# A change to a kernel

A Trainium2 kernel in raw Bass. Each change is traced through the code before it is run; then its result is given, and at the end why.

## The inputs

From the reference program:

~~~python
D_MODEL = 1024
BATCH = 1
SEQ = 256
DEPTH = 2
RET_HEADS = 4
RET_QK_DIM = 128
RET_V_DIM = 256
RET_CHUNK = 128
SB_HEADS = 8
SB_HEAD_DIM = 128
SB_BLOCK = 128
D_FF = 4 * D_MODEL
ROPE_BASE = 10000.0
NORM_EPS = 1e-6
GN_EPS = 1e-5
RET_QK = RET_HEADS * RET_QK_DIM
RET_V = RET_HEADS * RET_V_DIM
SB_W = SB_HEADS * SB_HEAD_DIM
IN_SIZES = (RET_QK, RET_QK, RET_V, RET_V, SB_W, SB_W, SB_W, D_MODEL, D_MODEL)
D_IN = RET_QK * 2 + RET_V * 2 + SB_W * 3 + D_MODEL * 2
DEPTH_2 = 1
D_MIX = D_MODEL
POOL_WINDOWS = (2, 4, 8, 16)
POOL_GROUPS = len(POOL_WINDOWS)
POOL_CH = 64
POOL_WIDTH = POOL_GROUPS * POOL_CH
MAX_WIN = max(POOL_WINDOWS)
HGRN_WIDTH = D_MIX - POOL_WIDTH
HGRN_HEAD_DIM = 128
HGRN_HEADS = HGRN_WIDTH // HGRN_HEAD_DIM
CHUNK = 64
D_FF_2 = 4 * D_MODEL
RMS_EPS = 1e-5
IN_WIDTH = POOL_WIDTH + 4 * HGRN_WIDTH
_drawn_inputs = setup_inputs
def setup_inputs(seed=0):
    out = dict(first_inputs(seed))
    for name, value in second_inputs(seed + 1).items():
        if name != "x":
            out[name + "_2"] = value
    return out
def setup_inputs(seed=0):
    import zlib
    import numpy as np
    out = dict(_drawn_inputs(seed))
    spreads = {}
    factors = {'hgrn_norm_g_2': 2.67}
    for name, (base, spread) in spreads.items():
        noise = np.random.default_rng([zlib.crc32(name.encode()), seed]).standard_normal(out[name].shape)
        drawn = base * np.exp(spread * noise) if base else spread * noise
        out[name] = __import__('jax').numpy.asarray(drawn.astype(out[name].dtype))
    for name, factor in factors.items():
        out[name] = (out[name] * factor).astype(out[name].dtype)
    return out
~~~

## The kernel

This version passes the check below. Parts that the changes do not touch are left out, as marked.

~~~python
import math
from contextlib import ExitStack
import numpy as np
import concourse.bass as bass
from concourse import mybir
F32 = mybir.dt.float32
F32R = mybir.dt.float32r
U32 = mybir.dt.uint32
U8 = mybir.dt.uint8
ALU = mybir.AluOpType
ACT = mybir.ActivationFunctionType
P = 128
D = 1024
T = 256
TILES = T // P
KT = D // P
DEPTH = 2
HALF = 512
RET_H, SB_H, HG_H = 4, 8, 6
# ... lines 20 to 27 left out
NORM_EPS, RMS_EPS, GN_EPS = 1e-6, 1e-5, 1e-5
# ... lines 29 to 31 left out
LAYER_PIECES = MIX_PIECES + MLP_PIECES
FF_PAIRS = MLP_PIECES // 2
MIX_USES, MLP_USES, MIX2_USES = 36, FF_PAIRS, 13
LAYER_USES = MIX_USES + MLP_USES
ALL_PIECES = DEPTH * LAYER_PIECES + MIX2_PIECES + MLP_PIECES
class Place:
    def __init__(self, fixed, *terms):
        self.fixed = fixed + sum(reg * stride for reg, stride in terms if isinstance(reg, int))
        self.terms = tuple(t for t in terms if not isinstance(t[0], int))
    def __add__(self, n):
        return Place(self.fixed + n, *self.terms)
    def slot(self, n):
        assert all(stride % n == 0 for _, stride in self.terms)
        return self.fixed % n
    def count(self, more=0, per=1):
        v = self.fixed // per + more
        for reg, stride in self.terms:
            v = reg * (stride // per) + v
        return v
def constants():
    f = np.float32
    half = P // 2
# ... lines 54 to 63 left out
    before = (s < t).astype(f)
# ... lines 65 to 82 left out
def build(nc, x, w_in, p_ret, p_sb, w_out, w_up, w_down, g_mix, g_mlp, g_final, norm_mix_g_2, w_in_2, pool_w_2,
# ... lines 84 to 86 left out
    with ctx:
# ... lines 88 to 104 left out
        xs = place("xs", [P, TILES, D], F32)
        hT = place("hT", [P, KT, 2 * T], F32R)
        gain = place("gain", [P, 2, D], F32)
        htok_at = at[0]
        htok = place("htok", [P, TILES, D], F32)
# ... lines 110 to 112 left out
        wide_scale = place("wide_scale", [P, 2], F32)
# ... lines 114 to 117 left out
        rstd = place("rstd", [P, 2], F32)
# ... lines 119 to 163 left out
        wide = place("wide", [P, TILES, D], F32, squares_at)
        wide_sq = place("wide_sq", [P, TILES, D], F32, squares_at + TILES * D * 4)
# ... lines 166 to 177 left out
        hv = place("hv", [P, TILES, HG_H * P], F32)
        st = place("st", [P, HG_H * TILES, P], F32)
# ... lines 180 to 186 left out
        ps = ctx.enter_context(nc.psum_tensor("ps", [P, 8, HALF], F32))
        def sem(name):
            return ctx.enter_context(nc.semaphore(name))
        raw_in = [sem(f"raw_in{i}") for i in range(SLOTS)]
        hi_ready = sem("hi_ready")
        lo_ready = sem("lo_ready")
        piece_used = sem("piece_used")
        pair_act = sem("pair_act")
        pair_free = sem("pair_free")
        consts_in, masks_in = sem("consts_in"), sem("masks_in")
        x_in = [sem("x_in0"), sem("x_in1")]
# ... lines 198 to 204 stand in the diff
        rstd_ready = sem("rstd_ready")
        h_ready = sem("h_ready")
        h_hi, h_lo, row_sq, row_mean, row_ready = (sem(n) for n in ("h_hi", "h_lo", "row_sq", "row_mean", "row_ready"))
        h_turned = sem("h_turned")
        out_full = sem("out_full")
        down_full = sem("down_full")
        z_full, z_masked, z_abs, sb_exp, softplus, log_beta, neg_log_rest = (
            sem(n) for n in ("z_full", "z_masked", "z_abs", "sb_exp", "softplus", "log_beta", "neg_log_rest"))
        after_full, log_weight, weight_exp, sb_out, sb_hi, sb_lo = (
            sem(n) for n in ("after_full", "log_weight", "weight_exp", "sb_out", "sb_hi", "sb_lo"))
        ret_summed, square_rounded = sem("ret_summed"), sem("square_rounded")
        rest_rounded, rest_split = sem("rest_rounded"), sem("rest_split")
        turned, rope_cos, rope_sin, rope_done = (sem(n) for n in ("turned", "rope_cos", "rope_sin", "rope_done"))
        ret_scores, ret_decayed, ret_out, ret_copied, ret_mean, ret_centred, ret_squared, ret_var = (
            sem(n) for n in ("ret_scores", "ret_decayed", "ret_out", "ret_copied", "ret_mean", "ret_centred",
                             "ret_squared", "ret_var"))
        ret_log, ret_rstd, ret_normed, ret_gated, ret_hi, ret_lo = (
            sem(n) for n in ("ret_log", "ret_rstd", "ret_normed", "ret_gated", "ret_hi", "ret_lo"))
        gate_clamped, gate_exp, gate_soft, gate_max, gate_sig, gate_done = (
            sem(n) for n in ("gate_clamped", "gate_exp", "gate_soft", "gate_max", "gate_sig", "gate_done"))
        branch_a, branch_b, merged, merged_hi, merged_lo = (
            sem(n) for n in ("branch_a", "branch_b", "merged", "merged_hi", "merged_lo"))
        u_squared, u_hi, u_lo = (sem(n) for n in ("u_squared", "u_hi", "u_lo"))
        consts2_in, cols_in, pads_zero, pool_w_zero, pool_w_in = (
            sem(n) for n in ("consts2_in", "cols_in", "pads_zero", "pool_w_zero", "pool_w_in"))
        lb_step, pool_step, pool_full, pool_hi = (
            sem(n) for n in ("lb_step", "pool_step", "pool_full", "pool_hi"))
        f_clamped, f_soft, f_ls, f_kexp_in, f_kexp, f_k, f_ez, f_floor, f_floor_log, f_log, f_cum = (
            sem(n) for n in ("f_clamped", "f_soft", "f_ls", "f_kexp_in", "f_kexp", "f_k", "f_ez", "f_floor",
                             "f_floor_log", "f_log", "f_cum"))
        silu_clamped, silu_exp, silu_soft, silu_max, silu_sig, silu_done, g_gated, g_scaled = (
            sem(n) for n in ("silu_clamped", "silu_exp", "silu_soft", "silu_max", "silu_sig", "silu_done", "g_gated",
                             "g_scaled"))
        e_first, e_second, e_exp, x_first, x_second, pairs_full, pairs_placed = (
            sem(n) for n in ("e_first", "e_second", "e_exp", "x_first", "x_second", "pairs_full", "pairs_placed"))
        o_full, o_copied, o_squared, o_mean, o_log, o_rstd, o_normed, o_gated, o_hi, y_lo = (
            sem(n) for n in ("o_full", "o_copied", "o_squared", "o_mean", "o_log", "o_rstd", "o_normed", "o_gated",
                             "o_hi", "y_lo"))
        out_sent = sem("out_sent")
# ... lines 244 to 258 left out
            return 4 + 2 * t + c
        GATES = {"rg": 0, "ga": 4, "gb": 8}
        def stages(k):
            todo = []
            for name, at_piece in (("sb_after", 9), ("sb_out", 11), ("sb_rest", 8), ("sb_logs", 7), ("sb_scores", 6)):
                for p in range(SB_H // 2):
                    if k == at_piece + 3 * p:
# ... lines 266 to 272 stand in the diff
            return todo
        def mixer2_piece(k):
            for name, n in (("f", 3), ("q", 3), ("pool", 1), ("v", 3), ("g", 3), ("wout", 4)):
                if k < n:
                    return name, k
                k -= n
        PAIRS = [("diag", 0), ("diag", 1)] + [("level", n) for n in range(len(LEVELS))] + [("cross", 0)]
        UNITS = len(LEVELS) + 1
# ... lines 281 to 290 left out
        def _(sp):
            def piece_in(piece, source):
                sp.wait_ge(piece_used, piece.count(1))
                s = piece.slot(SLOTS)
                d = raw[:, s, :].rearrange("p (k c) -> p k c", k=source.shape[1])
                sp.dma_start(d, source).then_inc(raw_in[s], 16)
            def gain_load(n, source, read=None):
                sp.wait_ge(*(read or (h_ready, n.count(1) * 4)))
                sp.dma_start(gain[:, n.slot(2), :], source.partition_broadcast(P)).then_inc(gain_in[n.slot(2)], 16)
            def across(w, column):
                return w.rearrange("(k p) c -> p k c", p=P)[:, :, column:column + 256]
            def along(w, row, column):
                return w.rearrange("(k p) c -> p k c", p=P)[:, row:row + 4, column:column + HALF]
            def mlp_loads(piece, up, down, beside=None):
                ups = up.rearrange("(k p) (i c) -> i p k c", p=P, c=256)
# ... lines 306 to 309 left out
                with sp.Fori(0, (FF_PAIRS - 4) // 2) as i:
# ... lines 311 to 319 left out
            def x_load(t):
                sp.dma_start(xs[:, t, :], xt[t]).then_inc(x_in[t], 16)
            x_load(0)
            gain_load(Place(0), g_mix[0])
            sp.dma_start(sq_c[:, 0, :], square[:, 0]).then_inc(ident_in, 16)
            for L in range(DEPTH):
                for k in range(MIX_PIECES):
# ... lines 327 to 330 left out
                    if kind in ("sbv", "rv"):
                        source = along(w_in[L], 4 * (i % 2), column + HALF * (i // 2))
                    elif column is not None:
                        source = across(w_in[L], column + 256 * i)
                    elif kind == "wout":
                        source = along(w_out[L], 4 * (i // 2), HALF * (i % 2))
# ... lines 337 to 341 left out
                    if k == 3 and L == 0:
                        sp.dma_start(sq_c[:, 1:5, :], square[:, 1:5]).then_inc(masks_in, 16)
                        sp.dma_start(mask_c[:, :], mask).then_inc(masks_in, 16)
# ... lines 345 to 348 left out
                    if k == 8 and L == 0:
                        sp.dma_start(rope_c[:, :, :], rope).then_inc(consts_in, 16)
                        sp.dma_start(decay_c[:, :, :], decay).then_inc(consts_in, 16)
                    if k == 12 and L == 1:
                        sp.dma_start(levels_c[:, :, :], levels).then_inc(cols_in, 16)
                        for row, part, n in ((LB_LOGIT, hgrn_lb_logits_2, HG_H), (HNORM, hgrn_norm_g_2, HG_H),
                                             (PSCALE, pool_scale_2, 2)):
                            sp.dma_start(hcol[:, row, 0:n], part[0].rearrange("(h p) -> p h", p=P),
                                         allow_slow_non_contiguous=True).then_inc(cols_in, 16)
                    if k == 16 and L == 1:
                        sp.wait_ge(pool_w_zero, 1)
                        for g in range(len(WINDOWS)):
                            lo = 64 * (g % 2)
                            sp.dma_start(pool_w[lo:lo + 64, g // 2, lo:lo + 64], pool_w_2[0, g]).then_inc(pool_w_in, 16)
                mlp_loads(Place(MIX_PIECES, (L, LAYER_PIECES)), w_up[L], w_down[L],
                          (lambda: gain_load(Place(5), norm_mix_g_2[0])) if L else None)
            first = DEPTH * LAYER_PIECES
            for k in range(MIX2_PIECES):
                kind, i = mixer2_piece(k)
                column = {"pool": 0, "q": 256, "f": 1024, "v": 1792, "g": 2560}.get(kind)
                source = (along(w_out_2[0], 4 * (i // 2), HALF * (i % 2)) if kind == "wout"
                          else across(w_in_2[0], column + 256 * i))
                piece_in(Place(first + k), source)
                if k == 3:
                    gain_load(Place(6), norm_mlp_g_2[0], (x_ready, 4 * 6))
                if k == 3:
                    sp.wait_ge(x_ready, 4 * 6)
                    sp.dma_start(restart_c[:, :], restart).then_inc(consts2_in, 16)
                    sp.dma_start(counts_c[:, :, :], counts).then_inc(consts2_in, 16)
            mlp_loads(Place(first + MIX2_PIECES), w_up_2[0], w_down_2[0])
# ... lines 379 to 387 stand in the diff
                return pe.matmul(o, lhsT, rhs, start=start, stop=stop)
            def split_ready(piece):
                pe.wait_ge(lo_ready, piece.count(1))
                s = piece.slot(SLOTS)
                return w_hi[:, s, :], w_lo[:, s, :]
            def across(piece, use, moving, between=None):
                hi, lo = split_ready(piece)
                pe.wait_ge(pair_free, use.count(1))
                for m in range(2):
                    bank = ps[:, 2 * use.slot(2) + m, :]
# ... lines 398 to 401 left out
                    if m == 0 and between:
                        between()
# ... lines 404 to 409 left out
            def turn_tile(n, t, c):
                pe.wait_ge(h_ready, n.count(0) * 4 + (8 + 2 * t + c + 1))
                for k in range(4):
                    last = pe.transpose(ps[:, token_bank(t, c), k * P:(k + 1) * P],
                                        htok[:, t, c * HALF + k * P:c * HALF + (k + 1) * P], ident)
                last.then_inc(h_turned, 1)
            def hi_products(piece, use, t):
# ... lines 417 to 419 left out
                tokens = slice(t * P, (t + 1) * P)
                for m in range(2):
                    bank = ps[:, 2 * use.slot(2) + m, :].rearrange("p (s t) -> p s t", s=2)
                    for k in range(KT):
                        both = hT[:, k, :].rearrange("p (s t) -> p s t", s=2)
                        mm(bank[:, :, tokens], w_hi[:, piece.slot(SLOTS), k * 256 + m * P:k * 256 + (m + 1) * P],
                           both[:, :, tokens], t == 0 and k == 0, False)
            def lo_products(piece, use):
                pe.wait_ge(lo_ready, piece.count(1))
                for m in range(2):
                    bank = ps[:, 2 * use.slot(2) + m, T:2 * T]
                    for k in range(KT):
# ... lines 432 to 443 stand in the diff
                    lo_products(piece + j, use + j)
            def down_products(piece, slot, t, c, first, last_one):
                hi, lo = split_ready(piece)
                for k in range(2):
                    w = slice(k * D + c * HALF, k * D + (c + 1) * HALF)
                    last = three(ps[:, 4 + 2 * t + c, :], uT[:, slot, k, :], t, hi[:, w], lo[:, w],
                                 first and k == 0, last_one and k == 1)
                return last
            def down(piece, i, first, slot):
                pe.wait_ge(u_lo, i.count(1))
                for t, c in BY_TILE:
                    last = down_products(piece, slot, t, c, first, False)
# ... lines 456 to 462 stand in the diff
                    up = Place(use.fixed + 2, *use.terms, (i, 2))
                    for j in range(2):
                        across(here + 2 * j, up + j, hT)
                        down(here + (2 * j + 1), Place(1 + j, *stage, (i, 2)), False, (1 + j) % 2)
                across(piece + 27, use + 14, hT)
                across(piece + 28, use + 15, hT)
                down(piece + 29, Place(13, *stage), False, 1)
                pe.wait_ge(u_lo, Place(15, *stage).count(1))
                for t in range(TILES):
# ... lines 472 to 480 left out
            def out_products(piece, i, t, moving):
                hi, lo = split_ready(piece)
                for k in range(4):
                    w = slice(k * HALF, (k + 1) * HALF)
# ... lines 485 to 487 left out
            def out_piece(piece, i, moving=hT):
                for t in range(TILES):
                    last = out_products(piece, i, t, moving)
                last.then_inc(piece_used, 1)
            def out_by_token(n, piece, moving=hT):
                out_products(piece, 2, 0, moving).then_inc(out_full, 1)
                out_products(piece + 1, 3, 0, moving).then_inc(out_full, 1)
                turn_tile(n, 0, 0)
                out_products(piece, 2, 1, moving).then_inc(piece_used, 1)
                turn_tile(n, 0, 1)
# ... lines 498 to 502 left out
            for L in range(DEPTH):
                mixer_norm = Place(0, (L, 2))
                turn_tile(mixer_norm, 0, 0)
                turn_tile(mixer_norm, 0, 1)
                def stage(name, i):
                    pair, head = Place(i, (L, SB_H // 2)), Place(i, (L, RET_H))
# ... lines 509 to 547 left out
                    elif name == "ret_scores":
# ... lines 549 to 552 left out
                        causal(ps[:, 4, :], k[:, 0:P], k[:, P:T], retqkv[:, i, 0, :]).then_inc(ret_scores, 1)
                    elif name == "ret_out":
# ... lines 555 to 560 left out
                        last.then_inc(ret_out, 1)
                    elif name == "ret_mean":
# ... lines 563 to 565 left out
                        mm(ps[:, 6, 0:T], mean_w, rsum[:, :], True, True).then_inc(ret_mean, 1)
                    elif name == "ret_var":
                        pe.wait_ge(ret_summed, head.count(1) * 2)
                        mm(ps[:, 7, 0:T], mean_w, rsq[:, 0, :], True, True).then_inc(ret_var, 1)
                for k in range(MIX_PIECES):
# ... lines 571 to 573 left out
                    if kind in ("sbv", "rv"):
                        def products(j, t, half):
                            hi, lo = split_ready(piece + j)
                            row = i % 2 + j
                            for kk in (2 * half, 2 * half + 1):
                                w = slice(kk * HALF, (kk + 1) * HALF)
                                last = three(ps[:, 2 * use.slot(2) + t, :], hT[:, 4 * row + kk, :], t, hi[:, w], lo[:, w],
# ... lines 581 to 584 left out
                        if k == 0:
# ... lines 586 to 591 left out
                            turn_tile(mixer_norm, 1, 0)
                            turn_tile(mixer_norm, 1, 1)
# ... lines 594 to 600 left out
                        elif k > 1:
                            for t in range(TILES):
# ... lines 603 to 613 left out
                    else:
                        if kind == "pret":
                            pe.wait_ge(ret_lo, Place(RET_H - 1, (L, RET_H)).count(1))
# ... lines 617 to 620 left out
                        stage(*s)
                mlp(Place(1, (L, 2)), ((L, FF_PAIRS),), Place(MIX_PIECES, (L, LAYER_PIECES)),
                    Place(MIX_USES, (L, LAYER_USES)))
            first, use0 = DEPTH * LAYER_PIECES, DEPTH * LAYER_USES
            turn_tile(Place(4), 0, 0)
            turn_tile(Place(4), 0, 1)
# ... lines 627 to 633 stand in the diff
                    pe.wait_ge(pairs_placed, n - 1)
                o = ps[:, 4 + 2 * (n % 2):6 + 2 * (n % 2), :].rearrange("p b c -> p (b c)")
                if kind == "diag":
                    for j in range(6):
                        h, t = divmod(6 * i + j, 2)
                        c = slice(t * P, (t + 1) * P)
                        last = mm(o[:, j * P:(j + 1) * P], hk[:, h, c], hq[:, h, c], True, True)
                elif kind == "level":
# ... lines 642 to 645 left out
                    for j in range(HG_H * TILES):
                        tokens = slice((j % 2) * P, (j % 2 + 1) * P)
# ... lines 648 to 658 left out
            def slot(n):
                if n == UNIT_SLOT:
                    pe.wait_ge(f_k, 3)
                    pe.wait_ge(silu_done, 3)
                    pairs(0)
                    pairs(1)
                if 0 <= n - UNIT_SLOT < UNITS:
                    pairs(2 + n - UNIT_SLOT)
                if n == OUT_SLOT:
                    pe.wait_ge(pairs_placed, len(PAIRS))
                    for r in range(3):
                        for j in range(2):
                            h = 2 * r + j
                            o, c = ps[:, 4 + r, j * T:(j + 1) * T], slice(h * P, (h + 1) * P)
                            mm(o[:, 0:P], hv[:, 0, c], st[:, 2 * h, :], True, True)
                            mm(o[:, P:T], hv[:, 0, c], cross[:, h, :], True, False)
                            last = mm(o[:, P:T], hv[:, 1, c], st[:, 2 * h + 1, :], False, True)
                        last.then_inc(o_full, 1)
                if n == OUT_SLOT + 1:
                    pe.wait_ge(pool_step, 9)
                    pe.wait_ge(pool_w_in, 16 * len(WINDOWS))
                    for b in range(2):
                        last = mm(ps[:, 7, b * T:(b + 1) * T], pool_w[:, b, :], pmix[:, b, :], True, True)
                    last.then_inc(pool_full, 1)
                    for r in range(3):
                        pe.wait_ge(o_copied, r + 1)
                        pe.wait_ge(o_squared, r + 1)
                        mm(ps[:, 4 + r, :], mean_w, hb[:, 2 * r:2 * r + 2, :], True, True).then_inc(o_mean, 1)
            for k in range(MIX2_PIECES):
                kind, i = mixer2_piece(k)
                piece, use = Place(first + k), Place(use0 + k)
# ... lines 690 to 712 left out
        def _(act):
            def convert(piece):
                s = piece.slot(SLOTS)
                act.wait_ge(raw_in[s], piece.count(1, SLOTS) * 16)
                for half in HALVES:
                    act.activation(w_hi[:, s, half], raw[:, s, half], ACT.Copy).then_inc(hi_ready, 1)
            def carry_cross(piece, use):
                act.wait_ge(piece_used, piece.count(SLOTS + 1))
                b = 2 * use.slot(2)
                act.activation(carry[:, use.slot(2), :, :], ps[:, b:b + 2, T:2 * T], ACT.Copy).then_inc(pair_act, 1)
            def square_sum(n, t, c):
                act.wait_ge(x_ready, n.count(0) * 4 + (2 * t + c + 1))
                half = slice(c * HALF, (c + 1) * HALF)
                act.activation(htok[:, t, half], xs[:, t, half], ACT.Square, scale=D ** -0.5,
                               accum_out=sumsq[:, 2 * t + c:2 * t + c + 1]).then_inc(sq_ready, 1)
# ... lines 728 to 732 left out
            def mlp(n, h, stage, piece, use, more):
# ... lines 734 to 736 left out
                for t in range(TILES):
                    act.wait_ge(x_ready, n.count(1) * 4)
# ... lines 739 to 761 left out
            for L in range(DEPTH):
# ... lines 763 to 778 left out
                def stage(name, i):
# ... lines 780 to 795 left out
                    elif name == "ret_out":
                        act.wait_ge(ret_out, head.count(1))
# ... lines 798 to 804 left out
                    elif name == "ret_var":
                        act.wait_ge(ret_var, head.count(1))
# ... lines 807 to 840 left out
            first, use0 = DEPTH * LAYER_PIECES, DEPTH * LAYER_USES
            def wide_square(t, c):
                q = slice(c * HALF, (c + 1) * HALF)
                act.wait_ge(wide_ready, 2 * t + c + 1)
# ... lines 845 to 858 left out
            for t in range(TILES):
                act.wait_ge(rstd_ready, 2 * 2 + (t + 1))
                act.activation(xs[:, t, :], wide[:, t, :], ACT.Copy, scale=rstd[:, t:t + 1]).then_inc(x_ready, 2)
# ... lines 862 to 882 left out
            for k in range(MIX2_PIECES):
# ... lines 884 to 904 left out
                h2 = slice(2 * i, 2 * i + 2)
                if 1 <= k <= 3:
                    last2 = slice(2 * k - 2, 2 * k)
# ... lines 908 to 943 left out
                for r in gated_beside(k):
                    act.wait_ge(o_gated, r + 1)
                    act.activation(yT[:, 2 + 2 * r:4 + 2 * r, 0:T], ho[:, 2 * r:2 * r + 2, :],
                                   ACT.Copy).then_inc(o_hi, 1)
            mlp(Place(6), Place(5), Place(2), Place(first + MIX2_PIECES), Place(use0 + MIX2_USES), False)
            for t, c in BY_TILE:
# ... lines 950 to 958 stand in the diff
                    pool.wait_ge(mean_ready, m.count(0) * 2 + (t + 1))
                    pool.tensor_tensor(rstd[:, c], meansq[:, c], powers[:, 0:1], ALU.pow).then_inc(rstd_ready, 1)
            def mlp(stage, eps):
                for t in range(TILES):
                    c = slice(t, t + 1)
                    pool.wait_ge(row_sq, stage.count(0) * 2 + (t + 1))
                    pool.tensor_tensor(row_sumsq[:, c], row_sumsq[:, c], eps, ALU.add).then_inc(row_mean, 1)
# ... lines 966 to 969 left out
            pool.memset(powers[:, 1:2], -1.0).then_inc(small_set, 1)
            pool.memset(rms_eps[:, :], RMS_EPS).then_inc(small_set, 1)
            pool.memset(gn_eps[:, :], GN_EPS).then_inc(small_set, 1)
            pool.memset(norm_eps[:, 0:1], NORM_EPS).then_inc(small_set, 1)
            pool.memset(norm_eps[:, 1:2], RMS_EPS).then_inc(small_set, 1)
            pool.wait_ge(small_set, 6)
# ... lines 976 to 986 stand in the diff
                        pool.wait_ge(gate_sig, Place(GATES[kind] + i, (L, 12)).count(1))
                        g = gr[:, 2 * i:2 * i + 2, :]
                        pool.tensor_tensor(g, g, gtmp[:, :, :], ALU.mult).then_inc(gate_done, 1)
                    for name, i in stages(k):
                        pair = Place(i, (L, SB_H // 2))
                        if name == "ret_out":
                            head = Place(i, (L, RET_H))
                            pool.wait_ge(ret_copied, head.count(1))
                            if i:
                                pool.wait_ge(ret_mean, head.count(0))
                            pool.tensor_tensor(rsum[:, :], ry[:, i % 2, 0, :], ry[:, i % 2, 1, :],
                                               ALU.add).then_inc(ret_summed, 1)
                        elif name == "ret_mean":
                            pool.wait_ge(ret_squared, Place(i, (L, RET_H)).count(1))
                            pool.tensor_tensor(rsq[:, 0, :], rsq[:, 0, :], rsq[:, 1, :], ALU.add).then_inc(ret_summed, 1)
                        elif name == "rotate":
                            pool.wait_ge(turned, Place(i, (L, 2)).count(1))
                            v = retqkv[:, :, i, :]
                            pool.tensor_tensor(v, v, rope_c[:, 0:1, :].to_broadcast([P, RET_H, T]),
                                               ALU.mult).then_inc(rope_cos, 1)
                mlp(Place(0, (L, 1)), norm_eps[:, 0:1])
            first = DEPTH * LAYER_PIECES
            for t in range(TILES):
                c = slice(t, t + 1)
                pool.wait_ge(sq_ready, 8 + 2 * (t + 1))
                pool.tensor_scalar(meansq[:, c], sumsq[:, 2 * t:2 * t + 1], sumsq[:, 2 * t + 1:2 * t + 2], NORM_EPS,
                                   ALU.add, ALU.add).then_inc(mean_ready, 1)
                pool.wait_ge(mean_ready, 4 + (t + 1))
                pool.tensor_scalar(row_bias[:, c], meansq[:, c], RMS_EPS, None, ALU.mult).then_inc(wide_step, 1)
                pool.wait_ge(wide_sq_ready, 2 * (t + 1))
                pool.wait_ge(wide_step, 3 * t + 1)
                pool.tensor_scalar(wide_scale[:, c], wide_sums[:, 2 * t:2 * t + 1], wide_sums[:, 2 * t + 1:2 * t + 2],
                                   row_bias[:, c], ALU.add, ALU.add).then_inc(wide_step, 1)
                pool.wait_ge(wide_step, 3 * t + 2)
                pool.tensor_tensor(wide_scale[:, c], wide_scale[:, c], powers[:, 0:1], ALU.pow).then_inc(wide_step, 1)
                pool.tensor_tensor(rstd[:, c], meansq[:, c], powers[:, 0:1], ALU.pow).then_inc(rstd_ready, 1)
# ... lines 1023 to 1027 left out
            pool.tensor_tensor(hcol[:, LB_P, :], lbs[1], hcol[:, LB_INV, :], ALU.mult).then_inc(lb_step, 1)
# ... lines 1029 to 1031 left out
            pool.tensor_scalar(lbs[3], lbs[2], -1.0, 1.0, ALU.mult, ALU.add).then_inc(lb_step, 1)
# ... lines 1033 to 1054 left out
            def first_side(n):
# ... lines 1056 to 1059 left out
                pool.tensor_tensor(v, v, kk, ALU.mult).then_inc(x_first, 1)
            for k in range(MIX2_PIECES):
                kind, i = mixer2_piece(k)
                if 1 <= k <= 3:
                    pool.wait_ge(f_kexp, k)
                    last2 = slice(2 * k - 2, 2 * k)
                    v = hk[:, last2, :]
                    pool.tensor_tensor(v, v, lbs[3][:, last2].unsqueeze(2).to_broadcast([P, 2, T]),
                                       ALU.mult).then_inc(f_k, 1)
                for u in units_beside(k):
                    sides_beside(u)
                if k == LAST_UNITS:
# ... lines 1072 to 1075 left out
                    for j, w in enumerate((1, 2, 4, 8)):
                        b = slice(0 if j < 2 else 1, 2)
# ... lines 1078 to 1084 left out
                if kind == "g":
                    pool.wait_ge(silu_sig, 4 + i)
                    v = hg[:, 2 * i:2 * i + 2, :]
                    pool.tensor_tensor(v, v, htmp[:, :, :], ALU.mult).then_inc(g_gated, 1)
                    pool.wait_ge(g_gated, i + 1)
                    pool.tensor_tensor(v, v, hcol[:, HNORM, 2 * i:2 * i + 2].unsqueeze(2).to_broadcast([P, 2, T]),
                                       ALU.mult).then_inc(g_scaled, 1)
            mlp(Place(2), norm_eps[:, 1:2])
            scales(Place(3), RMS_EPS)
        @block.vector
        def _(dve):
            def convert(piece):
                s = piece.slot(SLOTS)
                for n, half in enumerate(HALVES):
                    dve.wait_ge(hi_ready, piece.count(0) * 2 + (n + 1))
                    last = dve.tensor_tensor(w_lo[:, s, half], raw[:, s, half], w_hi[:, s, half].bitcast(F32),
                                             ALU.subtract)
                last.then_inc(lo_ready, 1)
            def split_lo(o, hi, value):
                return dve.tensor_tensor(o, value, hi.bitcast(F32), ALU.subtract)
            def add_cross(use, o):
                dve.wait_ge(pair_act, use.count(1))
                b = 2 * use.slot(2)
                dve.tensor_tensor(o, ps[:, b:b + 2, 0:T], carry[:, use.slot(2), :, :], ALU.add).then_inc(pair_free, 1)
# ... lines 1109 to 1120 stand in the diff
                         ps[:, token_bank(t, c), :].rearrange("p (k c) -> p k c", c=P)).then_inc(h_lo, 1)
            def down_sum(n, h, stage, piece, t, c):
                q = quarter(t, c)
                if t == 0 and c == 0:
                    dve.wait_ge(row_ready, stage.count(1) * 2)
                if (t, c) == (1, 1):
# ... lines 1127 to 1129 left out
                dve.scalar_tensor_tensor(out=xs[:, t, q], in0=ps[:, 4 + 2 * t + c, :], scalar=row_scale[:, t:t + 1],
                                         in1=xs[:, t, q], op0=ALU.mult, op1=ALU.add).then_inc(x_ready, 1)
            def mlp(n, h, stage, piece, use, more):
                def out_row(t, c):
# ... lines 1134 to 1138 left out
                    dve.tensor_tensor(xs[:, t, q], ps[:, 4 + 2 * t + c, :], xs[:, t, q], ALU.add).then_inc(x_ready, 1)
                    dve.wait_ge(x_ready, n.count(0) * 4 + (2 * t + c + 1))
                    dve.wait_ge(gain_in[n.slot(2)], n.count(1, 2) * 16)
                    dve.tensor_tensor(htok[:, t, q], xs[:, t, q], gain[:, n.slot(2), q], ALU.mult).then_inc(h_ready, 1)
# ... lines 1143 to 1150 left out
                convert(piece + 1)
                convert(piece + 2)
                def up(piece, use, i, slot, before=True, ahead=True):
                    if before:
                        dve.wait_ge(u_lo, i.count(0))
                    dve.wait_ge(pair_act, use.count(1))
                    b = 2 * use.slot(2)
                    dve.tensor_tensor(us[:, :, :], ps[:, b:b + 2, 0:T], carry[:, use.slot(2), :, :],
                                      ALU.add).then_inc(pair_free, 1)
                    dve.wait_ge(pair_free, use.count(3))
                    dve.scalar_tensor_tensor(out=usq[:, :, :], in0=us[:, :, :], scalar=0.0, in1=us[:, :, :],
                                             op0=ALU.max, op1=ALU.mult).then_inc(u_squared, 1)
                    if ahead:
                        convert(piece + 3)
                    dve.wait_ge(u_squared, i.count(1))
                    dve.tensor_copy(uT[:, slot, :, 0:T], usq[:, :, :]).then_inc(u_hi, 1)
                    dve.wait_ge(u_hi, i.count(1))
# ... lines 1168 to 1174 stand in the diff
                    here, u = Place(piece.fixed + 3, *piece.terms, (i, 4)), Place(use.fixed + 2, *use.terms, (i, 2))
                    for j in range(2):
                        up(here + 2 * j, u + j, count(2 + j, (i, 2)), j)
                        convert(here + (2 * j + 4))
                up(piece + 27, use + 14, count(14), 0)
                convert(piece + 31)
                up(piece + 28, use + 15, count(15), 2, ahead=False)
                if more:
                    convert(piece + 32)
            for L in range(DEPTH):
                mixer_norm, here = Place(0, (L, 2)), Place(0, (L, LAYER_PIECES))
                before = (Place(1), Place(1), Place(0), Place(MIX_PIECES))
                if L:
                    down_sum(*before, 0, 0)
                    down_sum(*before, 0, 1)
                    convert(here + 1)
                norm_rows(mixer_norm, Place(L), 0)
                if L:
                    down_sum(*before, 1, 0)
                else:
                    convert(here)
                turned_lo(mixer_norm, 0, 0)
                turned_lo(mixer_norm, 0, 1)
                if L:
                    down_sum(*before, 1, 1)
                norm_rows(mixer_norm, Place(L), 1)
                if not L:
                    convert(here + 1)
                turned_lo(mixer_norm, 1, 0)
                turned_lo(mixer_norm, 1, 1)
                convert(here + 2)
                def stage(name, i):
                    pair, head = Place(i, (L, SB_H // 2)), Place(i, (L, RET_H))
                    if name == "sb_scores":
                        dve.wait_ge(z_full, pair.count(1))
                        dve.scalar_tensor_tensor(out=zs[:, :, :], in0=ps[:, 4:6, 0:CAUSAL], scalar=SB_SCALE,
                                                 in1=mask_c[:, :].unsqueeze(1).to_broadcast([P, 2, CAUSAL]),
                                                 op0=ALU.mult, op1=ALU.add).then_inc(z_masked, 1)
                        dve.wait_ge(z_masked, pair.count(1))
                        dve.scalar_tensor_tensor(out=soft[:, :, :], in0=zs[:, :, :], scalar=-1.0, in1=zs[:, :, :],
                                                 op0=ALU.mult, op1=ALU.min).then_inc(z_abs, 1)
# ... lines 1216 to 1235 left out
                    elif name == "rotate":
# ... lines 1237 to 1241 left out
                        dve.tensor_tensor(tmp, ps[:, 4:6, :].rearrange("p b (h t) -> p (b h) t", h=2),
                                          rope_c[:, 1:2, :].to_broadcast([P, RET_H, T]), ALU.mult).then_inc(rope_sin, 1)
# ... lines 1244 to 1246 left out
                    elif name == "ret_scores":
                        dve.wait_ge(ret_scores, head.count(1))
                        dve.tensor_tensor(rs[:, :], ps[:, 4, 0:CAUSAL], decay_c[:, i, :], ALU.mult).then_inc(ret_decayed, 1)
                    elif name == "ret_mean":
                        dve.wait_ge(ret_mean, head.count(1))
                        y = ry[:, i % 2, :, :]
                        dve.tensor_tensor(y, y, ps[:, 6:7, 0:T].to_broadcast([P, 2, T]), ALU.subtract).then_inc(ret_centred, 1)
                    elif name == "ret_var":
                        y = ry[:, i % 2, :, :]
                        dve.wait_ge(ret_rstd, head.count(1))
                        dve.tensor_tensor(y, y, rrstd[:, :].unsqueeze(1).to_broadcast([P, 2, T]), ALU.mult).then_inc(ret_normed, 1)
                        dve.wait_ge(ret_normed, head.count(1))
                        dve.wait_ge(gate_done, head.count(1))
                        dve.tensor_tensor(y, y, gr[:, 2 * i:2 * i + 2, :], ALU.mult).then_inc(ret_gated, 1)
# ... lines 1261 to 1264 left out
                for k in range(MIX_PIECES):
# ... lines 1266 to 1268 left out
                    if kind in ("sbv", "rv"):
                        if i % 2 == 1:
                            dve.wait_ge(pair_act, use.count(1))
                            b = ps[:, 2 * use.slot(2) + 1, :]
                            if kind == "sbv":
                                dve.tensor_copy(sbv[:, 1, HALF * (i // 2):HALF * (i // 2 + 1)], b).then_inc(pair_free, 1)
# ... lines 1275 to 1287 left out
                    elif kind in ("psb", "pret"):
# ... lines 1289 to 1295 left out
                        rows = slice(2 * i, 2 * i + 2)
                        part = Place(i, (L, 4))
                        dve.wait_ge(pair_free, use.count(3))
                        if kind == "psb":
                            dve.tensor_tensor(gates[:, 1, rows, :], gates[:, 1, rows, :], gtmp[:, :, :],
                                              ALU.mult).then_inc(branch_b, 1)
                        else:
                            dve.tensor_tensor(gtmp[:, :, :], gates[:, 0, rows, :], gtmp[:, :, :],
                                              ALU.mult).then_inc(branch_a, 1)
# ... lines 1305 to 1312 left out
                    if gate is not None:
# ... lines 1314 to 1318 left out
                        if kind == "rg" and i or kind == "ga" and i == 0:
                            dve.wait_ge(gate_done, Place(i if kind == "rg" else RET_H, (L, RET_H)).count(0))
                        dve.tensor_scalar(gtmp[:, :, :], g, GATE_FLOOR, None, ALU.max).then_inc(gate_clamped, 1)
                    if k < MIX_PIECES - 2:
                        convert(piece + AHEAD)
                    if gate is not None:
                        dve.wait_ge(gate_soft, gate.count(1))
                        dve.scalar_tensor_tensor(out=gtmp[:, :, :], in0=g, scalar=-1.0, in1=gtmp[:, :, :],
                                                 op0=ALU.mult, op1=ALU.max).then_inc(gate_max, 1)
# ... lines 1328 to 1333 left out
                    Place(MIX_USES, (L, LAYER_USES)), True)
            first, use0 = DEPTH * LAYER_PIECES, DEPTH * LAYER_USES
            dve.wait_ge(gain_in[0], 3 * 16)
            def wide_sum(t, c):
                q = quarter(t, c)
                down_sum(Place(3), Place(3), Place(1), Place(first - MLP_PIECES), t, c)
# ... lines 1340 to 1351 stand in the diff
            wide_sum(1, 0)
            turned_lo(Place(4), 0, 0)
            turned_lo(Place(4), 0, 1)
            wide_sum(1, 1)
            wide_rows(1)
            turned_lo(Place(4), 1, 0)
            turned_lo(Place(4), 1, 1)
            convert(Place(first + 1))
            convert(Place(first + 2))
# ... lines 1361 to 1382 left out
            def second_side(n):
# ... lines 1384 to 1389 left out
                dve.tensor_tensor(v, v, q, ALU.mult).then_inc(x_second, 1)
            def put(n):
# ... lines 1392 to 1394 left out
                if kind == "diag":
                    dve.tensor_tensor(st[:, 6 * i:6 * i + 6, :], o.rearrange("p (j c) -> p j c", c=P),
                                      ident.unsqueeze(1).to_broadcast([P, 6, P]), ALU.mult).then_inc(pairs_placed, 1)
                else:
# ... lines 1399 to 1403 left out
                    dve.copy_predicated(
                        out=st[:, :, :].rearrange("p j (b two m) -> p j b two m", two=2, m=m)[:, :, :, 1, :],
                        mask=mask.unsqueeze(1).to_broadcast([P, HG_H * TILES, CHUNK // m, m]),
# ... lines 1407 to 1412 left out
            for k in range(MIX2_PIECES):
# ... lines 1414 to 1416 left out
                if kind == "v":
                    dve.wait_ge(pair_act, use.count(1))
                    dve.tensor_copy(hv[:, 1, 256 * i:256 * (i + 1)],
                                    ps[:, 2 * use.slot(2) + 1, 0:256]).then_inc(pair_free, 1)
# ... lines 1421 to 1460 left out
                if kind == "f":
# ... lines 1462 to 1467 left out
                    dve.tensor_tensor(fl, fl, hcol[:, LB, h2].unsqueeze(2).to_broadcast([P, 2, T]),
                                      ALU.mult).then_inc(f_floor, 1)
# ... lines 1470 to 1473 left out
                if kind in ("q", "g"):
                    dve.wait_ge(silu_soft, n + 1)
                    dve.scalar_tensor_tensor(out=htmp[:, :, :], in0=v, scalar=-1.0, in1=htmp[:, :, :],
                                             op0=ALU.mult, op1=ALU.max).then_inc(silu_max, 1)
                    if kind == "q":
                        dve.wait_ge(silu_sig, n + 1)
                        dve.tensor_tensor(v, v, htmp[:, :, :], ALU.mult).then_inc(silu_done, 1)
# ... lines 1481 to 1488 left out
                if k == LAST_UNITS:
                    dve.wait_ge(pool_step, 4)
                    for g in range(len(WINDOWS)):
                        rows = slice(64 * (g % 2), 64 * (g % 2) + 64)
                        dve.tensor_tensor(pmix[rows, g // 2, :], pads[rows, g + 1, g // 2, PAD:],
                                          counts_c[rows, g // 2, :], ALU.mult).then_inc(pool_step, 1)
# ... lines 1495 to 1497 left out
                if k == LAST_UNITS + 1:
# ... lines 1499 to 1502 left out
                    for r in range(3):
# ... lines 1504 to 1506 left out
                        dve.tensor_tensor(v, v, hk[:, 2 * r:2 * r + 2, :], ALU.mult).then_inc(o_normed, 1)
                    dve.wait_ge(pool_hi, 2)
                    for b in range(2):
                        dve.scalar_tensor_tensor(out=yT[:, b, T:2 * T], in0=ps[:, 7, b * T:(b + 1) * T],
                                                 scalar=hcol[:, PSCALE, b:b + 1], in1=yT[:, b, 0:T].bitcast(F32),
                                                 op0=ALU.mult, op1=ALU.subtract).then_inc(y_lo, 1)
                for r in gated_beside(k):
# ... lines 1514 to 1516 left out
                    dve.tensor_tensor(v, v, hg[:, hs, :], ALU.mult).then_inc(o_gated, 1)
                    dve.wait_ge(o_hi, r + 1)
                    split_lo(yT[:, 2 + 2 * r:4 + 2 * r, T:2 * T], yT[:, 2 + 2 * r:4 + 2 * r, 0:T], v).then_inc(y_lo, 1)
            dve.wait_ge(x_ready, 4 * 6)
# ... lines 1521 to 1544 left out
~~~

## The check

Each version is built for the chip and then run in the instruction-level simulator with its race detector on. The run must end, and the outputs must be finite and agree with the reference within bounds. A version can fail by a data race, a semaphore race, a deadlock, NaN or inf, wrong values, a read of memory that it has not written, or a refusal by the build. The simulator fills memory that was never written with NaN and refuses most reads of bytes that still belong to an earlier tile. The race detector takes semaphore waits and drains, with what follows from them, as order. Queue order serves between TensorE's matmuls and transposes, except in the row-tile case below; on another engine it does not order a compute instruction's write after an earlier compute instruction's read, whatever the distance. It also counts as data races, when nothing orders them, two engines on one PSUM bank and 32-partition quadrant, reads included; two matmuls from different row tiles of one tiling mode into one bank and quadrant; and two Pool instructions in which different Q7 cores both read or both write the same 16 partitions, the cores being counted from each operand's start partition. A wait on an engine's compute instruction covers its earlier compute instructions. Most reads of SBUF or PSUM bytes last written under another tensor's name are refused, padding included.

## Change 1, to the kernel above

~~~diff
--- before.py
+++ after.py
@@ -198,7 +198,7 @@
         ident_in = sem("ident_in")
         gain_in = [sem("gain_in0"), sem("gain_in1")]
         small_set = sem("small_set")
-        x_ready = sem("x_ready")
+        x_ready, row_gained = sem("x_ready"), sem("row_gained")
         sq_ready = sem("sq_ready")
         wide_ready, wide_sq_ready, wide_step = (sem(n) for n in ("wide_ready", "wide_sq_ready", "wide_step"))
         mean_ready = sem("mean_ready")
@@ -266,7 +266,7 @@
                         todo.append((name, p))
             if k in (18, 19):
                 todo.append(("rotate", k - 18))
-            for name, at_piece in (("ret_var", 27), ("ret_mean", 25), ("ret_out", 23), ("ret_scores", 21)):
+            for name, at_piece in (("ret_var", 28), ("ret_mean", 25), ("ret_out", 23), ("ret_scores", 21)):
                 for h in range(RET_H):
                     if k == at_piece + 2 * h:
                         todo.append((name, h))
@@ -379,9 +379,11 @@
             gain_load(Place(7), final_norm_g_2, (h_ready, 8 + 4 * 5))
             ot = out.rearrange("b (n p) d -> (b n) p d", p=P)
             for t in range(TILES):
-                sp.wait_ge(h_ready, 8 + 4 * 6 + 2 * (t + 1))
-                sp.dma_start(ot[t], htok[:, t, :]).then_inc(out_sent, 16)
-            sp.wait_ge(out_sent, 16 * TILES)
+                for c in range(2):
+                    half = slice(c * HALF, (c + 1) * HALF)
+                    sp.wait_ge(h_ready, 8 + 4 * 6 + 2 * t + c + 1)
+                    sp.dma_start(ot[t][:, half], htok[:, t, half]).then_inc(out_sent, 16)
+            sp.wait_ge(out_sent, 16 * 2 * TILES)
         @block.tensor
         def _(pe):
             def mm(o, lhsT, rhs, start, stop):
@@ -432,12 +434,13 @@
                         last = mm(bank, w_lo[:, piece.slot(SLOTS), k * 256 + m * P:k * 256 + (m + 1) * P],
                                   hT[:, k, 0:T], False, k == KT - 1)
                 last.then_inc(piece_used, 1)
-            def across_by_token(n, piece, use, between):
+            def across_by_token(n, piece, use, between, after):
                 turned_at = n.count(0) * 4
                 pe.wait_ge(h_lo, turned_at + 2)
                 hi_products(piece, use, 0)
                 between()
                 hi_products(piece + 1, use + 1, 0)
+                after()
                 pe.wait_ge(h_lo, turned_at + 4)
                 for j in range(2):
                     hi_products(piece + j, use + j, 1)
@@ -456,7 +459,7 @@
                 last.then_inc(piece_used, 1)
             def mlp(n, stage, piece, use):
                 turn_tile(n, 1, 0)
-                across_by_token(n, piece, use, lambda: turn_tile(n, 1, 1))
+                across_by_token(n, piece, use, lambda: turn_tile(n, 1, 1), lambda: None)
                 down(piece + 2, Place(0, *stage), True, 0)
                 with pe.Fori(0, (FF_PAIRS - 4) // 2) as i:
                     here = Place(piece.fixed + 3, *piece.terms, (i, 4))
@@ -627,7 +630,7 @@
             def turn_other():
                 turn_tile(Place(4), 1, 0)
                 turn_tile(Place(4), 1, 1)
-            across_by_token(Place(4), Place(first), Place(use0), turn_other)
+            across_by_token(Place(4), Place(first), Place(use0), lambda: None, turn_other)
             def pairs(n):
                 kind, i = PAIRS[n]
                 if n >= 2:
@@ -950,9 +953,12 @@
                 square_sum(Place(7), t, c)
         @block.gpsimd
         def _(pool):
-            def scales(m, eps):
+            def scales(m, eps, arriving=False):
                 for t in range(TILES):
                     c = slice(t, t + 1)
+                    if arriving:
+                        pool.wait_ge(x_in[t], 16)
+                        pool.sem_inc(x_ready, 2)
                     pool.wait_ge(sq_ready, m.count(0) * 4 + 2 * (t + 1))
                     pool.tensor_scalar(meansq[:, c], sumsq[:, 2 * t:2 * t + 1], sumsq[:, 2 * t + 1:2 * t + 2], eps,
                                        ALU.add, ALU.add).then_inc(mean_ready, 1)
@@ -976,11 +982,8 @@
             pool.sem_inc(piece_used, SLOTS)
             pool.sem_inc(pair_free, 2)
             pool.sem_inc(h_ready, 8)
-            for t in range(TILES):
-                pool.wait_ge(x_in[t], 16)
-                pool.sem_inc(x_ready, 2)
             for L in range(DEPTH):
-                scales(Place(L), NORM_EPS)
+                scales(Place(L), NORM_EPS, arriving=not L)
                 for k in range(MIX_PIECES):
                     kind, i = mixer_piece(k)
                     if kind == "rg":
@@ -1109,12 +1112,14 @@
             def quarter(t, c):
                 return slice(c * HALF, (c + 1) * HALF)
             def norm_rows(n, m, t):
+                dve.wait_ge(sq_ready, m.count(0) * 4 + 2 * (t + 1))
+                dve.wait_ge(gain_in[n.slot(2)], n.count(1, 2) * 16)
+                dve.tensor_tensor(htok[:, t, :], xs[:, t, :], gain[:, n.slot(2), :], ALU.mult).then_inc(row_gained, 1)
+                dve.wait_ge(row_gained, m.count(0) * 2 + (t + 1))
                 dve.wait_ge(rstd_ready, m.count(0) * 2 + (t + 1))
-                dve.wait_ge(gain_in[n.slot(2)], n.count(1, 2) * 16)
                 for c in range(2):
                     q = quarter(t, c)
-                    dve.scalar_tensor_tensor(out=htok[:, t, q], in0=xs[:, t, q], scalar=rstd[:, t:t + 1],
-                                             in1=gain[:, n.slot(2), q], op0=ALU.mult, op1=ALU.mult).then_inc(h_ready, 1)
+                    dve.tensor_scalar(htok[:, t, q], htok[:, t, q], rstd[:, t:t + 1], None, ALU.mult).then_inc(h_ready, 1)
             def turned_lo(h, t, c):
                 dve.wait_ge(h_hi, h.count(0) * 4 + (2 * t + c + 1))
                 split_lo(hT[:, 4 * c:4 * c + 4, T + t * P:T + (t + 1) * P], hT[:, 4 * c:4 * c + 4, t * P:(t + 1) * P],
@@ -1168,7 +1173,8 @@
                     split_lo(uT[:, slot, :, T:2 * T], uT[:, slot, :, 0:T], usq[:, :, :]).then_inc(u_lo, 1)
                 count = lambda i, *more: Place(i, *((reg, stride * FF_PAIRS) for reg, stride in stage.terms), *more) \
                     + stage.fixed * FF_PAIRS
-                up(piece, use, count(0), 0, before=False)
+                up(piece, use, count(0), 0, before=False, ahead=False)
+                convert(piece + 3)
                 up(piece + 1, use + 1, count(1), 1)
                 convert(piece + 5)
                 with dve.Fori(0, (FF_PAIRS - 4) // 2) as i:
@@ -1340,12 +1346,15 @@
                 dve.wait_ge(x_ready, 4 * 4 + (2 * t + c + 1))
                 dve.tensor_tensor(wide[:, t, q], xs[:, t, q], gain[:, 0, q], ALU.mult).then_inc(wide_ready, 1)
             def wide_rows(t):
+                dve.wait_ge(sq_ready, 8 + 2 * (t + 1))
+                dve.wait_ge(gain_in[1], 3 * 16)
+                dve.tensor_tensor(htok[:, t, :], wide[:, t, :], gain[:, 1, :], ALU.mult).then_inc(row_gained, 1)
+                dve.wait_ge(row_gained, 4 + (t + 1))
                 dve.wait_ge(wide_step, 3 * (t + 1))
-                dve.wait_ge(gain_in[1], 3 * 16)
                 for c in range(2):
                     q = quarter(t, c)
-                    dve.scalar_tensor_tensor(out=htok[:, t, q], in0=wide[:, t, q], scalar=wide_scale[:, t:t + 1],
-                                             in1=gain[:, 1, q], op0=ALU.mult, op1=ALU.mult).then_inc(h_ready, 1)
+                    dve.tensor_scalar(htok[:, t, q], htok[:, t, q], wide_scale[:, t:t + 1], None,
+                                      ALU.mult).then_inc(h_ready, 1)
             wide_sum(0, 0)
             wide_sum(0, 1)
             wide_rows(0)
~~~

### Trace

1. Hunks in diff order.
- New semaphore `row_gained`.
- `ret_var` starts at piece 28 instead of 27.
- SP stores output by half row, waiting on single `h_ready` steps.
- `across_by_token` gains a second hook, `after`. MLP passes an empty one; the wide norm moves `turn_other` there (banks 6, 7).
- Pool's `x_ready` increments move inside `scales`, for L=0.
- `norm_rows` becomes gain multiply into `htok`, then an in-place scale by `rstd`.
- The first `up` of the MLP converts `piece + 3` later.
- `wide_rows` is split the same way, from `wide`, `gain[:, 1]` and `wide_scale`.

2. Semaphore `row_gained`. `norm_rows` waits for `m*2 + t + 1`: 1, 2 at m=0 and 3, 4 at m=1. `wide_rows` waits for `4 + (t + 1)`, so 5, 6. A last norm at m=3 would wait for 7, 8. One increment per row gives exactly these, all from DVE. The count holds.

3. `ret_var` at 28. Heads 0..3:
- `ret_scores`: 21, 23, 25, 27
- `ret_out`: 23, 25, 27, 29
- `ret_mean`: 25, 27, 29, 31
- `ret_var`: was 27, 29, 31, 33, now 28, 30, 32, 34

The list puts `ret_var` first within a piece. In the old code piece 27 therefore ran var(0), mean(1), out(2), scores(3). Now piece 27 runs mean(1), out(2), scores(3), and var(0) follows at piece 28. Does out(2) share storage with a head 0 that is not finished?

4. Pool reads `ry[:, i % 2, 0, :]` and DVE uses `y = ry[:, i % 2, :, :]`. Heads 0 and 2 share `ry[:, 0]`. Pool waits for `ret_copied` before it sums `ry`, and ACT's `ret_out` branch waits for `ret_out`, so ACT's copy out of PSUM fills `ry`. The copy lines themselves are left out. DVE in var(0) still needs the old contents: `dve.tensor_tensor(y, y, rrstd...)` after `dve.wait_ge(ret_rstd, head.count(1))`, then the gate multiply, and then the split that raises `ret_lo`.

5. Who raises `ret_rstd`? ACT's `ret_var` branch waits for `ret_var`; the names `ret_log` and `ret_rstd` and the missing lines fit a Ln and an Exp there. On ACT the sequence is now copy(2) into `ry[:, 0]` at piece 27, then rstd(0) at piece 28. The Trainium skill's TensorE page states that ScalarE's queue is strict FIFO, so rstd(0) cannot pass a waiting copy(2).

6. Two cases remain for copy(2).
- ACT waits for head 0's readers of `ry` (`ret_lo` or `ret_gated` at 1). That value needs DVE's var(0), which needs `ret_rstd >= 1`, which sits behind the waiting ACT instruction. This is a cycle at L=0.
- ACT has no such wait. The copy then replaces head 0's centred values before DVE normalises them.

The old code passed with DVE's last read of head 0 ordered before ACT's overwrite. ACT's own rstd for head 0 precedes DVE's `ret_lo` split, so ACT's FIFO alone did not supply that order. The printed PE lines give no indirect chain either: `ret_decayed` for head 2 comes from piece 25. An explicit wait in the left-out ACT lines is therefore the likely case, and it makes the cycle.

7. Can another engine break the cycle? PE may run ahead to piece 28 and issue var(0), since `ret_summed >= 2` was reached at piece 25. That supplies `ret_var`, but ACT is still held at copy(2). Pool's out(2) also waits for `ret_copied >= 3`. Nothing else computes `rrstd` in the printed lines.

8. Statistic buffers, briefly. `rsq` for head 1 is filled around piece 27 while PE reads head 0's at 28. If ACT waits for PE's `ret_var`, PE could supply it by running one piece ahead, so this place alone need not hang. The squaring lines are left out.

9. SP stores. With t=0, c=0 the wait is 8+24+1 = 33; the last is 36. `norm_rows` raises `h_ready` once per half, and four stores give `16 * 2 * TILES` = 64. The tail's calls are left out; the counts agree if it uses `norm_rows`.

10. Pool's arrivals. Row 0 adds 2, and ACT's row 0 squares wait for 1 and 2, so `sq_ready >= 2` does not need row 1. Row 1 then adds 2 for waits of 3 and 4. No cycle shows.

11. `norm_rows`. ACT's Square writes `htok` as scratch, and `sq_ready` at `4m + 2(t+1)` covers row t. `xs` order reaches DVE through `x_in`, `x_ready` and `sq_ready`. The in-place scale waits for `row_gained`. The gain reload waits for a later `h_ready`, so its read is covered.

12. PE's `after`. Row 0 products use pair banks 0 to 3 and need only `h_lo` + 2; the row 1 transposes wait for `h_ready` and write banks 6, 7 before the `h_lo` + 4 wait. The MLP's late `convert(piece + 3)` precedes `up(piece + 1)`, and `down(piece + 2)` needs only earlier conversions. Both close.

13. `wide_rows` reads `wide[:, t, :]`, written just before on DVE with `wide_ready`. The old `wide_step` wait covered that through ACT's wide squares. The new wait is on `sq_ready`, whose squares wait for `x_ready` only. If ACT squares `xs` before `wide`, nothing covers the last half's write. The Trainium skill's VectorE page warns that a same-engine read after write is not safe without a semaphore. ACT's order there is left out, so this is a possible race, well after layer 0.

14. Weighing. The `ry` rotation of two is violated on every schedule, in layer 0, ahead of the possible race on `wide`. The likely form is ACT at head 2's copy waiting for head 0's completion, which needs ACT's own later rstd(0). A race on `ry` is the alternative if the wait is absent. The forecast is a deadlock in layer 0.

Verdict before the run: it deadlocks (chance of passing: 5 in 100).

### Result

The version failed with a data race.

~~~text
RaceCondition: Single-core race (core 0)
WRITE(rsq_92) without proper synchronization with prior op READ(rsq_92) which is PE instruction #987, but this WRITE is only synchronized with PE instructions through #948.
Prior Instruction I-1702 :  PE Matmult wait:S[ret_summed]>=2 out=[dt.float32@ps_set+3584:[[4096, 128], [1, 256]]] in=[dt.float32@rsq_92_set:[[512, 128], [1, 256]], dt.float32@sq_c_70_set+128:[[640, 128], [1, 128]]] start_tensor_calc=True stop_tensor_calc=True tile_size=(128, 128) tile_position=(0, 0)  update:S[ret_var]++1
Current Instruction I-6289 : ACT Activation wait:S[ret_centred]>=2 out=[dt.float32@rsq_92_set:[[512, 128], [1, 512]]] in=[dt.float32@ry_89_set+512:[[1024, 128], [1, 512]], 0, 1, 0] func=ActivationFunctionType.Square  update:S[ret_squared]++1
~~~

## Trying a fix

The message names ACT's Square for head 1 (`ret_centred` >= 2), which writes `rsq`, and PE's matmul for head 0 (`ret_summed` >= 2, raising `ret_var`), which reads it. ACT is synchronized only through PE #948, not #987. With `ret_var` at 27, the list ran `ret_var` of head 0 before `ret_mean` of head 1, so ACT's `ret_var` wait preceded the Square. The new 28 puts it after. One more wait at the Square would leave head 2's copy at piece 27 ahead of head 0's normalising of the same `ry` half. Restoring 27 orders both buffers. The same kind of lost cover is likely in `wide_rows`: `sq_ready` need not cover the last `wide` write, as `wide_step` did. It needs `wide_ready` at `2 * (t + 1)`.

~~~diff
--- before.py
+++ after.py
@@ -267,5 +267,5 @@
             if k in (18, 19):
                 todo.append(("rotate", k - 18))
-            for name, at_piece in (("ret_var", 28), ("ret_mean", 25), ("ret_out", 23), ("ret_scores", 21)):
+            for name, at_piece in (("ret_var", 27), ("ret_mean", 25), ("ret_out", 23), ("ret_scores", 21)):
                 for h in range(RET_H):
                     if k == at_piece + 2 * h:
@@ -1348,4 +1348,5 @@
             def wide_rows(t):
                 dve.wait_ge(sq_ready, 8 + 2 * (t + 1))
+                dve.wait_ge(wide_ready, 2 * (t + 1))
                 dve.wait_ge(gain_in[1], 3 * 16)
                 dve.tensor_tensor(htok[:, t, :], wide[:, t, :], gain[:, 1, :], ALU.mult).then_inc(row_gained, 1)
~~~

At 27 ACT again waits for head 0's `ret_var` before head 1's Square, and the `ry` rotation returns to its passing order. The `wide_ready` waits are for 2 and 4, which DVE's earlier `wide_sum` calls raise, so they cannot hang. The remaining risk is a second fault in the split norms, the moved transposes or the moved arrivals, whose counts agree in the printed code. A pass is likely. Chance of passing: 87 in 100.

The patched version passed the check.

The run confirms that 27, with the added wait, passes; it was not run on a chip. The first hunk cures the `rsq` race, but gives up the later `ret_var` for every head, head 3 included, whose `rsq` no later head's Square overwrites in its layer. The `wide_ready` wait rests on the order of ACT's squares in left-out lines. No run tested it alone, so its need is likely, not proven.

## Why change 1 failed

The deciding rule is that a write on one engine needs a semaphore chain from another engine's earlier read of the same bytes. It comes from the check, and the Trainium skill's architecture overview calls unsynchronised access by parallel engines a real hazard.

Before the change, `act.wait_ge(ret_var, head.count(1))` supplied that chain ahead of the next head's Square. A chip could be harmed: the overwrite can land first and give head 0 the wrong variance (not run).

The trace in hindsight. Step 3 asked only whether out(2) shares storage with unfinished head 0. It skipped mean(1), the first stage now ahead of var(0). Step 8 reached `rsq` but dismissed it with "PE could supply it by running one piece ahead". That assumed an ACT wait for `ret_var` before the Square. The printed wait is in the `ret_var` branch, now a piece later, and running ahead is permission, not order. Pool's and PE's `rsq[:, 0, :]`, with no head index, showed the single copy.

Steps 6, 7 and 14 rested the forecast of a deadlock on a guessed wait on `ry` in left-out lines, and the run reported a race on `rsq` instead. The message stops at head 1's Square, before copy(2), so the `ry` cycle or race was not shown. The restored order removes its premise.

Step 13's suspicion was reasonable: `wide_rows` had no printed `wide_ready` wait. The patched version adds `dve.wait_ge(wide_ready, 2 * (t + 1))`.

To carry over. When a pipeline stage moves by a piece, list every stage it now follows and check each buffer that the heads share, whether it has no head index, as `rsq`, or a rotating one, as `ry`. The wait inside the moved stage may be the only thing that ordered the next head's write after this head's read.
